# A change to a kernel

A Trainium2 kernel in raw Bass. Each change is traced through the code before it is run; then its result is given, and at the end why.

## The inputs

From the reference program:

~~~python
D_MODEL = 1024
BATCH = 1
SEQ = 512
DEPTH = 2
N_EVEN = (DEPTH + 1) // 2
N_ODD = DEPTH // 2
NORM_EPS = 1e-6
SSD_HEAD_DIM = 64
SSD_HEADS = 16
SSD_GROUPS = 2
SSD_HEADS_PER_GROUP = SSD_HEADS // SSD_GROUPS
SSD_STATE = 128
SSD_CHUNK = 128
CONV_WIDTH = 4
D_SSM = SSD_HEADS * SSD_HEAD_DIM
CONV_DIM = D_SSM + 2 * SSD_GROUPS * SSD_STATE
GLA_HEADS = 4
GLA_KEY_DIM = D_MODEL // 2
GLA_VAL_DIM = D_MODEL
GLA_HEAD_K = GLA_KEY_DIM // GLA_HEADS
GLA_HEAD_V = GLA_VAL_DIM // GLA_HEADS
GLA_GATE_RANK = 16
GLA_GATE_NORM = 16.0
GLA_CHUNK = 64
IN_SIZES = (D_SSM, CONV_DIM, SSD_HEADS, GLA_KEY_DIM, GLA_KEY_DIM, GLA_VAL_DIM, GLA_VAL_DIM, GLA_GATE_RANK)
IN_COLS = sum(IN_SIZES)
MIX_WIDTH = D_SSM + GLA_VAL_DIM
MLA_HEADS = 16
MLA_NOPE = 64
MLA_ROPE = 32
MLA_V = 64
MLA_Q_RANK = 384
MLA_KV_RANK = 256
ROPE_THETA = 10000.0
ATTN_BLOCK = 128
FFN_HIDDEN = -(-(8 * D_MODEL) // (3 * 256)) * 256
DEPTH_2 = 1
HG_HEADS = 8
HG_DK = 128
HG_DV = 128
HG_CHUNK = 64
RET_HEADS = 4
def setup_inputs(seed=0):
    out = dict(first_inputs(seed))
    for name, value in second_inputs(seed + 1).items():
        if name != "x":
            out[name + "_2"] = value
    return out
def setup_inputs(seed=0):
    import zlib
    import numpy as np
    out = dict(_drawn_inputs(seed))
    spreads = {}
    factors = {'ssd_norm': 2.933,
     'gla_norm': 3.985,
     'mix_norm_odd': 5.926,
     'q_lora_norm': 8.0,
     'kv_lora_norm': 6.973,
     'q_nope_norm': 8.0,
     'q_rope_norm': 8.0,
     'k_nope_norm': 8.0,
     'k_rope_norm': 8.0,
     'norm_mix_w_2': 3.226,
     'hg_norm_w_2': 24.043,
     'norm_ffn_w_2': 27.424,
     'final_norm_w_2': 7.752}
    for name, (base, spread) in spreads.items():
        noise = np.random.default_rng([zlib.crc32(name.encode()), seed]).standard_normal(out[name].shape)
        drawn = base * np.exp(spread * noise) if base else spread * noise
        out[name] = jnp.asarray(drawn.astype(out[name].dtype))
    for name, factor in factors.items():
        out[name] = (out[name] * factor).astype(out[name].dtype)
    return out
~~~

## The kernel

This version passes the check below. Parts that the changes do not touch are left out, as marked.

~~~python
import math
from contextlib import ExitStack, nullcontext
import numpy as np
import concourse.bass as bass
from concourse import mybir
F32 = mybir.dt.float32
F32R = mybir.dt.float32r
I32 = mybir.dt.int32
U32 = mybir.dt.uint32
ALU = mybir.AluOpType
ACT = mybir.ActivationFunctionType
AX = mybir.AxisListType
# ... lines 13 to 26 left out
        self.sem = ctx.enter_context(nc.semaphore(name))
        self.base = 0
    def at(self, n):
        return self.base + n
# ... lines 31 to 54 left out
    for name, top, low in (("q_sum_even", 1.5, 3.0), ("q_sum_odd", 3.0, 1.5)):
# ... lines 56 to 132 left out
        self.lo_done = tally("lo_done")
# ... lines 134 to 180 left out
        at, n = CONST_AT[name]
# ... lines 182 to 184 left out
    at = CONST_AT["ident"][0]
# ... lines 186 to 266 left out
    def low(self, dve, k):
        c = self.c
        dve.wait_ge(c.input_high.sem, c.input_high.at(k + 1))
        dve.scalar_tensor_tensor(c.h_lo[:, k, :], c.xT[:, k, :], self.weight(k), c.h_hi[:, k, :].bitcast(F32),
                                 ALU.mult, ALU.subtract).then_inc(c.input_low.sem, 1)
# ... lines 272 to 319 left out
    at = slice(SLOT, SLOT + width)
# ... lines 321 to 324 left out
    at = slice(SLOT, SLOT + width)
    pool.wait_ge(c.hi_done.sem, c.hi_done.at(2))
    pool.tensor_tensor(c.w_lo[:, at], c.ring[:, at], c.w_hi[:, at].bitcast(F32), ALU.subtract).then_inc(c.lo_done.sem, 1)
class Normal:
# ... lines 329 to 334 left out
        self.made, self.high, self.low, self.odd_low = c.normal_made, c.normal_high, c.normal_low, c.normal_odd_low
# ... lines 336 to 368 left out
        def low(k):
            dve.wait_ge(self.high.sem, self.high.at(k + 1))
            dve.tensor_tensor(self.lo(k), self.whole[:, k % 4, :], self.hi(k).bitcast(F32), ALU.subtract
                              ).then_inc(self.low.sem, 1)
# ... lines 373 to 385 left out
    def ready(self, pe, k):
        if k in self.BY_POOL:
            pe.wait_ge(self.odd_low.sem, self.odd_low.at(self.BY_POOL.index(k) + 1))
        else:
            pe.wait_ge(self.low.sem, self.low.at((0, 1, 2, 4, 6).index(k) + 1))
# ... lines 391 to 418 left out
        at = slice(s * SLOT, s * SLOT + piece.shape[1])
# ... lines 420 to 427 left out
        at = slice(k * P, (k + 1) * P)
# ... lines 429 to 853 left out
    def low(self, pool, m):
        c = self.c
        pool.wait_ge(c.hi_done.sem, c.hi_done.at(1 + m))
        pool.tensor_tensor(self.slot(c.w_lo, m), self.slot(c.ring, m), self.slot(c.w_hi, m).bitcast(F32), ALU.subtract
                           ).then_inc(c.lo_done.sem, 1)
# ... lines 859 to 908 left out
class FirstTiles:
# ... lines 910 to 926 left out
    def low(self, engine, k):
        engine.wait_ge(self.cut.sem, self.cut.at(k + 1))
        engine.tensor_tensor(self.lo(k), self.src(k), self.hi(k).bitcast(F32), ALU.subtract
                             ).then_inc((self.pool_lows if k in self.by_pool else self.lows).sem, 1)
    def products(self, pe, k, tiles=(0, 1)):
        c = self.c
        if k in self.by_pool:
            pe.wait_ge(self.pool_lows.sem, self.pool_lows.at(self.by_pool.index(k) + 1))
        else:
            pe.wait_ge(self.lows.sem, self.lows.at(self.by_vector.index(k) + 1))
        at = slice(k * P, (k + 1) * P)
# ... lines 938 to 1363 left out
def forget_attention(c, q, k, F, v, out, roots, gate, masks, masks_loaded, fill, first, block):
# ... lines 1365 to 1367 left out
    with ExitStack() as ctx:
# ... lines 1369 to 1403 left out
        with nullcontext(block):
# ... lines 1405 to 1565 left out
                        fill.silu_evicted(act, 3 + a)
                head_log(H - 4, 2)
                head_root(H - 4, 2)
                first.high(act, 0)
                keep_turn(H - 2)
                keep_turn(H - 1)
                outputs(H - 2)
                first.high(act, 1)
                outputs(H - 1)
                first.high(act, 2)
                first.high(act, 3)
                first.high(act, 4)
                sum_log(H - 2)
                sum_log(H - 1)
                head_root(H - 2, 2)
                for h in range(5, H):
                    first.high(act, h)
            @block.vector
            def _(dve):
                dve.sem_inc(c.bank_free.sem, 2)
                def decay(h, l):
                    if l == 0:
                        dve.wait_ge(diag_done.sem, diag_done.at(h + 1))
                        dve.tensor_tensor(q(h), q(h), F(h), ALU.mult).then_inc(q_made.sem, 1)
                        return
                    w = 2 ** (l - 1)
                    if l == 1:
                        dve.wait_ge(q_made.sem, q_made.at(h + 1))
                    else:
                        dve.wait_ge(moved.sem, moved.at(move(h, l - 1)))
                        dve.wait_ge(grown.sem, grown.at(growth(h, l - 1)))
                    if l <= MASKED:
                        dve.wait_ge(level_done.sem, level_done.at(level(h, l - 1)))
                    else:
                        dve.wait_ge(region_done.sem, region_done.at(region(h, l - 1)))
                    n = T // (2 * w)
                    by = products(h, w).rearrange("p (n x) -> p n x", x=2)
                    halves = lambda t: t.rearrange("p (n x w) -> p n x w", x=2, w=w)
                    for t, x in ((k(h), 0), (q(h), 1)):
                        dve.tensor_tensor(halves(t)[:, :, x, :], halves(t)[:, :, x, :],
                                          by[:, :, 1 - x].unsqueeze(2).broadcast_to([P, n, w]), ALU.mult).then_inc(moved.sem, 1)
                    dve.tensor_tensor(products(h, 2 * w), by[:, :, 0], by[:, :, 1], ALU.mult).then_inc(grown.sem, 1)
                def keep(h, l):
                    n = level(h, l) - 1
                    dve.wait_ge(level_done.sem, level_done.at(n + 1))
                    if n < 4:
                        dve.wait_ge(zeroed.sem, zeroed.at(1))
                        dve.wait_ge(masks_loaded.sem, masks_loaded.at(16))
                    if l == 0 and h >= 4:
                        dve.wait_ge(summed.sem, summed.at(h - 3))
                    masked(h, l, n % 2).then_inc(kept.sem, 1)
                def keep_base(h):
                    dve.wait_ge(region_done.sem, region_done.at(region(h, LV - 1)))
                    masked(h, MASKED, BASE[h % 2]).then_inc(base_kept.sem, 1)
                def masked(h, l, bank):
                    return dve.copy_predicated(A[:, h % 4, :].rearrange("p (n t) -> p n t", t=P),
                                               cut(masks, l).unsqueeze(1).broadcast_to([P, NCH, P]),
                                               c.ps[:, bank, :].rearrange("p (n t) -> p n t", t=P))
                def states(h):
                    if h >= 2:
                        dve.wait_ge(summed.sem, summed.at(h - 1))
                    dve.wait_ge(s_summed.sem, s_summed.at(h + 1))
                    for j in range(CARRY):
                        n = CARRY * h + j
                        bank = cut(c.ps[:, STATE[h], :], j)
                        if j:
                            dve.wait_ge(s_made.sem, s_made.at(n))
                            dve.scalar_tensor_tensor(S[:, h % 2, j, :], S[:, h % 2, j - 1, :], dec[:, h, j:j + 1], bank,
                                                     ALU.mult, ALU.add).then_inc(s_made.sem, 1)
                        else:
                            dve.tensor_copy(S[:, h % 2, 0, :], bank).then_inc(s_made.sem, 1)
                def last_gate(h):
                    dve.wait_ge(fill.curved.sem, fill.curved.at(h + 1))
                    dve.wait_ge(o_squared.sem, o_squared.at(h + 1))
                    dve.tensor_tensor(out(h), c.ps[:, OUT[h], :], gate(h), ALU.mult).then_inc(last_gated.sem, 1)
                def normal(h):
                    if h < H - 2:
                        dve.wait_ge(gated.sem, gated.at(h + 1))
                    else:
                        dve.wait_ge(last_gated.sem, last_gated.at(h - H + 3))
# ... lines 1646 to 1651 stand in the diff
                    for l in range(1, LV + 1):
                        for h in (a, a + 1):
                            if l <= MASKED:
                                keep(h, l - 1)
                            decay(h, l)
                            if l == LV:
                                keep_base(h)
                            if (h, l) == (H - 2, LV - 1):
                                normal(0)
                        if a and l in (2, 3):
# ... lines 1662 to 1667 stand in the diff
                normal(1)
                normal(2)
                first.low(dve, 1)
                last_gate(H - 2)
                normal(3)
                first.low(dve, 2)
                last_gate(H - 1)
                normal(4)
                first.low(dve, 3)
                normal(5)
                first.low(dve, 4)
                first.low(dve, 5)
                normal(6)
                normal(7)
                first.low(dve, 6)
                first.low(dve, 7)
            @block.gpsimd
            def _(pool):
                def gated_head(h):
                    pool.wait_ge(o_free.sem, o_free.at(h + 1))
                    pool.wait_ge(fill.curved.sem, fill.curved.at(h + 1))
                    pool.tensor_tensor(out(h), out(h), gate(h), ALU.mult).then_inc(gated.sem, 1)
                pool.sem_inc(c.lo_done.sem, 2)
# ... lines 1691 to 1702 stand in the diff
                gated_head(5)
                pool.wait_ge(base_kept.sem, base_kept.at(H))
                fill.low_both(pool)
    c.spend(1, zeroed)
    c.spend(H, diag_done, q_made, base_kept, turned, turn_kept, summed, o_squared, o_summed, o_log, o_rstd)
    c.spend(H - 2, sum_kept, o_free, gated)
    c.spend(2, last_gated)
    c.spend(H * MASKED, level_done, kept)
    c.spend(2 * H, region_done)
    c.spend(2 * H * LV, moved)
    c.spend(H * LV, grown)
    c.spend(H, s_summed)
    c.spend(CARRY * H, s_made)
    fill.close(direct=True, both=True)
class Decayed:
    def __init__(self, c, ctx, early, q, k, B):
        self.c, self.q, self.k, self.B = c, q, k, B
        self.across = c.sb(ctx, "k_across", [P, 4, T // 2])
        self.moved = c.sb(ctx, "moved", [P, 8, T])
        self.A = c.sb(ctx, "scores", [P, 2, T])
        self.later = c.sb(ctx, "later", [P, P], I32)
        self.dec = c.sb(ctx, "chunk_decay", [P, 4, NCH])
        self.E = c.sb(early, "decays", [P, 2, 2, T])
        self.gain = c.sb(early, "gains", [P, 3, 4, 8])
        tally = c.tally
        self.spread, self.grown, self.shrunk, self.gains_left, self.gains = (
            tally("spread"), tally("grown"), tally("shrunk"), tally("gains_left"), tally("gains"))
        self.decayed, self.carried, self.zeroed = tally("decayed"), tally("carried"), tally("zeroed")
    def kend(self, h):
        return self.moved[:, 2 * h, :]
    def qbegin(self, h):
        return self.moved[:, 2 * h + 1, :]
    def middles(self):
        return self.B[:].rearrange("p h (n w) -> p h n w", w=64)[:, :, :, 31]
    def vector(self, dve):
        B4 = self.B[:].rearrange("p h (j w) -> p h j w", w=P)
        mid = self.middles()
        def spread(h):
            if h >= 2:
                dve.wait_ge(self.decayed.sem, self.decayed.at(2 * (h - 1)))
            b = self.B[:, h, :].rearrange("p (n w) -> p n w", w=64)
            dve.tensor_tensor(self.E[:, h % 2, 0, :].rearrange("p (n w) -> p n w", w=64), b,
                              b[:, :, 31:32].broadcast_to([P, 8, 64]), ALU.subtract).then_inc(self.spread.sem, 1)
        def decay(h):
            q, k = self.q(h), self.k(h)
            dve.wait_ge(self.grown.sem, self.grown.at(h + 1))
            dve.scalar_tensor_tensor(q, q, 128.0 ** -0.5, self.E[:, h % 2, 1, :], ALU.mult, ALU.mult).then_inc(self.decayed.sem, 1)
            dve.wait_ge(self.shrunk.sem, self.shrunk.at(h + 1))
            dve.tensor_tensor(k, k, self.E[:, h % 2, 0, :], ALU.mult).then_inc(self.decayed.sem, 1)
        spread(0)
        spread(1)
        dve.tensor_tensor(self.gain[:, 0, :, :].rearrange("p h (j x) -> p h j x", x=2),
                          B4[:, :, :, P - 1].unsqueeze(3).broadcast_to([P, 4, NCH, 2]),
                          mid.rearrange("p h (j x) -> p h j x", x=2), ALU.subtract).then_inc(self.gains_left.sem, 1)
        dve.tensor_tensor(self.gain[:, 1, :, 0:4], mid[:, :, 1:8:2], mid[:, :, 0:8:2], ALU.subtract).then_inc(self.gains_left.sem, 1)
        dve.memset(self.A[:], 0.0).then_inc(self.zeroed.sem, 1)
        dve.tensor_copy(self.later[:], self.c.tri).then_inc(self.zeroed.sem, 1)
        for h in range(4):
            decay(h)
            if h + 2 < 4:
                spread(h + 2)
    def carry(self, dve):
        for h in range(4):
            def by(to, of, gain):
                n = gain.shape[1]
                dve.tensor_tensor(to.rearrange("p (n w) -> p n w", w=64), of, gain.unsqueeze(2).broadcast_to([P, n, 64]),
                                  ALU.mult).then_inc(self.carried.sem, 1)
            dve.wait_ge(self.decayed.sem, self.decayed.at(2 * h + 2))
            dve.wait_ge(self.gains.sem, self.gains.at(3))
            halves = self.k(h).rearrange("p (n w) -> p n w", w=64)
            by(self.kend(h), halves, self.gain[:, 0, h, :])
            by(self.across[:, h, :], halves[:, 0:8:2, :], self.gain[:, 1, h, 0:4])
            by(self.qbegin(h), self.q(h).rearrange("p (n w) -> p n w", w=64), self.gain[:, 2, h, :])
        dve.wait_ge(self.carried.sem, self.carried.at(12))
    def steps(self):
        def exps(h):
            def step(act):
                act.wait_ge(self.spread.sem, self.spread.at(h + 1))
                if h >= 2:
                    act.wait_ge(self.decayed.sem, self.decayed.at(2 * (h - 1)))
# ... lines 1783 to 2067 left out
    fill.close(direct=True, both=True)
# ... lines 2069 to 2073 left out
        self.low = c.sb(ctx, "gk_low", [P, 4, T])
# ... lines 2075 to 2105 left out
        c, low = self.c, self.low
# ... lines 2107 to 2270 left out
                    def low(p, m):
                            u, at = m % 2, slice((2 * (m % 2) + m // 2) * D, (2 * (m % 2) + m // 2 + 1) * D)
                            pool.wait_ge(c.hi_done.sem, c.hi_done.at(1 + m) + p * 4)
                            pool.tensor_tensor(c.w_lo[:, at], c.ring[:, u * SLOT:u * SLOT + D], c.w_hi[:, at].bitcast(F32),
                                               ALU.subtract).then_inc(c.lo_done.sem, 1)
# ... lines 2276 to 2424 left out
                def low(p):
                    at = slice(p % 2 * SLOT, p % 2 * SLOT + pieces[p].shape[1])
                    pool.wait_ge(c.hi_done.sem, c.hi_done.at(p + 1))
                    pool.tensor_tensor(c.w_lo[:, at], c.ring[:, at], c.w_hi[:, at].bitcast(F32), ALU.subtract
                                       ).then_inc(c.lo_done.sem, 1)
# ... lines 2430 to 3095 left out
    def low(self, dve, t):
        dve.wait_ge(self.high_made.sem, self.high_made.at(t + 1))
        dve.tensor_tensor(self.lo(t), self.whole[:, t % 4, :], self.hi(t).bitcast(F32), ALU.subtract
                          ).then_inc(self.low_made.sem, 1)
# ... lines 3100 to 3135 left out
    def low(self, dve, k):
        dve.wait_ge(self.high_made.sem, self.high_made.at(k + 1))
        dve.tensor_tensor(self.lo(k), self.a(k), self.hi(k).bitcast(F32), ALU.subtract).then_inc(self.low_made.sem, 1)
# ... lines 3139 to 3233 left out
LOW = -3e38
# ... lines 3235 to 3247 left out
def top16(dve, values, alt, out_v, out_i):
    return [lambda n: dve.max(out_v(n)[:, 0:8], values(n)),
            lambda n: dve.max_index(out_i(n)[:, 0:8], out_v(n)[:, 0:8], values(n)),
            lambda n: dve.match_replace(alt(n), out_v(n)[:, 0:8], values(n), LOW),
# ... lines 3252 to 3276 left out
def peer_stream(c, hh, hl, out):
    nc, d = c.nc, c.dram
    w = d["w_peer_q"]
    with ExitStack() as ctx:
# ... lines 3281 to 3358 left out
        with nc.Block() as block:
# ... lines 3360 to 3576 left out
                def low(m, i):
                    pool.wait_ge(c.hi_done.sem, c.hi_done.at(1) + m)
                    pool.tensor_tensor(at_slot(c.w_lo, i), at_slot(c.ring, i), at_slot(c.w_hi, i).bitcast(F32), ALU.subtract
                                       ).then_inc(c.lo_done.sem, 1)
# ... lines 3581 to 3735 left out
            def _(dve):
# ... lines 3737 to 3750 left out
                def choose(t):
                    ch.link(dve.tensor_copy(tf[:, t].rearrange("p m k -> p (m k)"), ti[:, t].rearrange("p m k -> p (m k)")))
                    def index(s):
                        return (tf[:, t].rearrange("p (h s) m -> p h s m", s=2)[:, :, s, :].unsqueeze(2)
                                .broadcast_to([P, 8, K16, K16]))
                    def pick(s):
                        return hot[:, s, :, :].rearrange("p (h k) m -> p h k m", k=K16)
                    Lanes(ch, 2).run([
# ... lines 3759 to 3764 left out
                        lambda s: dve.tensor_tensor(pick(s), pick(s), index(s), ALU.mult),
# ... lines 3766 to 3830 left out
                def low(n, i):
                    dve.wait_ge(weight_hi_done.sem, weight_hi_done.at(1) + n)
                    dve.tensor_tensor(weight_lo[:, i, :], act_in[:, i, :], weight_hi[:, i, :].bitcast(F32), ALU.subtract
                                      ).then_inc(weight_lo_done.sem, 1)
# ... lines 3835 to 4004 left out
~~~

## The check

Each version is built for the chip and then run in the instruction-level simulator with its race detector on. The run must end, and the outputs must be finite and agree with the reference within bounds. A version can fail by a data race, a semaphore race, a deadlock, NaN or inf, wrong values, a read of memory that it has not written, or a refusal by the build. The simulator fills memory that was never written with NaN and refuses most reads of bytes that still belong to an earlier tile.

## Change 1, to the kernel above

~~~diff
--- before.py
+++ after.py
@@ -1646,6 +1646,7 @@
                     dve.wait_ge(o_rstd.sem, o_rstd.at(h + 1))
                     first.normal(dve, h)
                 EVICT = ((0, 3), (0, 5), (0, 7), (2, 4), (2, 7), (4, 4), (4, 7), (6, 4))
+                LOW = ((0, 4), (0, 6), (2, 2), (2, 6), (4, 2), (4, 6))
                 for a in range(0, H, 2):
                     decay(a, 0)
                     decay(a + 1, 0)
@@ -1662,6 +1663,10 @@
                             states(a + l - 4)
                         if (a, l) in EVICT:
                             fill.evict(dve, EVICT.index((a, l)))
+                        if (a, l) in LOW:
+                            m = LOW.index((a, l)) + 2
+                            dve.wait_ge(c.lo_done.sem, c.lo_done.at(2 + m))
+                            fill.low(dve, m)
                 states(H - 2)
                 states(H - 1)
                 first.low(dve, 0)
@@ -1691,12 +1696,8 @@
                 pool.memset(A[:], 0.0).then_inc(zeroed.sem, 1)
                 fill.low(pool, 0)
                 fill.low(pool, 1)
-                for m in range(2, 6):
-                    fill.low(pool, m)
                 gated_head(0)
                 gated_head(1)
-                fill.low(pool, 6)
-                fill.low(pool, 7)
                 gated_head(2)
                 gated_head(3)
                 gated_head(4)
~~~

### Trace

1. Hunks in order.
 - Hunk 1 adds the local tuple `LOW`, six `(a, l)` pairs, in the vector block.
 - Hunk 2 adds, after `fill.evict`, a DVE wait on `c.lo_done` and `fill.low(dve, m)`. It reads `c.ring` and `c.w_hi`, writes `c.w_lo`, waits on `hi_done` and increments `lo_done`.
 - Hunk 3 removes Pool's lows 2 to 7; `low(pool, 0)`, `low(pool, 1)`, six `gated_head` calls and `fill.low_both(pool)` remain.

2. Does each low still run exactly once? `gated_head(0)` to `gated_head(5)` against `c.spend(H - 2, sum_kept, o_free, gated)` gives H = 8, so a = 0, 2, 4, 6. `LOW.index` runs 0..5, so m = 2..7. `EVICT` already holds l = 7, and `range(1, LV + 1)` visits it, so l = 2, 4 and 6 exist. In loop order: (0,4) m=2, (0,6) m=3, (2,2) m=4, (2,6) m=5, (4,2) m=6, (4,6) m=7. That is eight lows with Pool's two, and the `lo_done` total stays the same.

3. Can a `lo_done` wait be met by different increments, now that two engines raise it? Relative to its base, Pool gives 2 by `sem_inc(c.lo_done.sem, 2)`, then low 0 makes 3 and low 1 makes 4. DVE for m=2 waits at(4), which needs all of Pool's. Its low makes 5; m=3 waits at(5) and makes 6; m=5 waits at(7) and makes 8; m=7 waits at(9) and makes 10. Each increment is preceded by a wait on all earlier ones, so each value has one author.

4. Can Pool's `fill.low_both` raise `lo_done` before DVE's m=7? Before it stands `pool.wait_ge(base_kept.sem, base_kept.at(H))`. The eighth `base_kept` comes from `keep_base(7)` at (6, LV), after (4,6) in DVE's order. Queue order alone need not prove completion. Evict 7 at (6,4) lies between: it takes the product of piece 7, which needs low 7. The internals of `evict` and the PE block are left out. The data path low 7, product 7, evict 7, then `keep_base(7)` supports the order, and the Trainium skill's "VectorE: DVE Perf Modes" page gives in-order starts behind a pipeline flush.

5. Is `w_lo` free and are `ring` and `w_hi` filled when DVE writes? `low` first does `wait_ge(c.hi_done.sem, c.hi_done.at(1 + m))`; m=2 waits for 3, m=7 for 8. Before low 2 Pool had only a memset, a `sem_inc` and lows 0 and 1, with no other data wait. So protection against the products of m-2 came through `hi_done`, which carries to DVE equally. The overwrite of low m-2's slot is ordered by the new `lo_done` wait: low 2 waits for low 0, and low 3 for low 1. That closes the write-after-write across engines.

6. Does moving Pool's gated heads earlier expose anything? `gated_head(0)` waits `o_free.at(1)` and `fill.curved.at(1)`, its data conditions; `gated_head(2)` waits 3 and 3. It touches `out(h)` and `gate(h)`, not the weight slots. The removed lows carried only `hi_done` waits for weight pieces. Each head keeps its own pair of waits, which closes this as far as the printed lines go.

7. Can DVE deadlock at a new wait? Evict m must follow low m: low 2 (0,4) precedes evict 2 (0,7); 3 (0,6) precedes (2,4); 4 (2,2) precedes (2,7); 5 (2,6) precedes (4,4); 6 (4,2) precedes (4,7); 7 (4,6) precedes (6,4). Must low m have evict m-2 behind it? Evict 0 (0,3) precedes low 2; evict 1 (0,5) precedes low 3; evict 2 (0,7) precedes low 4; evict 3 (2,4) precedes low 5; evict 4 (2,7) precedes low 6; evict 5 (4,4) precedes low 7. With `dve.sem_inc(c.bank_free.sem, 2)`, banks do not close a cycle. The places of the highs on ACT and of the products on PE are left out; a product of m placed before level work that DVE needs to reach its low would hang. No printed line shows one.

8. Operands and names: `low(self, pool, m)` uses its engine argument only for a wait and `tensor_tensor`. `FirstTiles.low` on DVE has the same fp32 subtract form with a bitcast. All operands are SBUF tiles. Two SBUF inputs starting in different quadrants would be a hazard by the skill; these are full-height slots. The local `LOW` shadows `LOW = -3e38` only within this block, whose uses are the added lines. `m` feeds no printed closure there.

9. The riskiest new access is DVE's write of `w_lo` for m=2 beside Pool's earlier lows; `lo_done.at(2 + m)` together with `hi_done.at(1 + m)` closes it. The remaining doubt is a cycle through the unseen ACT and PE order. The forecast is a pass, with deadlock the likeliest failure.

Verdict before the run: it passes the check (chance of passing: 75 in 100).

### Result

The version passed the check.

## Why change 1 passed

A near version failed with a semaphore race:

~~~text
SemaphoreRace: DVE (I-11164) increments semaphore 110:lo_done from 248 to 249 and is not ordered after SP (I-10089)'s wait for it >= 248, which can be met by Pool (I-11674) (incremented it to 248) and also by this update: on hardware the wait may pass after either.
~~~

From that version to this one:

~~~diff
--- before.py
+++ after.py
@@ -1665,5 +1665,7 @@
                             fill.evict(dve, EVICT.index((a, l)))
                         if (a, l) in LOW:
-                            fill.low(dve, LOW.index((a, l)) + 2)
+                            m = LOW.index((a, l)) + 2
+                            dve.wait_ge(c.lo_done.sem, c.lo_done.at(2 + m))
+                            fill.low(dve, m)
                 states(H - 2)
                 states(H - 1)
~~~

The weak point is the first hand-over of `lo_done` from Pool to DVE. Pool adds 2, then low 0 makes 3 and low 1 makes 4, relative to the base. DVE's first low is m=2, at `(0, 4)`. The added line `dve.wait_ge(c.lo_done.sem, c.lo_done.at(2 + m))` makes it wait for 4, so its step from 4 to 5 cannot come before Pool's step to 4. Later DVE lows follow DVE's own increments.

The near version lacked that line: it had only `fill.low(dve, LOW.index((a, l)) + 2)`, whose own wait, if it is the printed `low(self, pool, m)`, is on `hi_done` alone. The message has DVE going from 248 to 249, while SP's wait for 248 can be met by Pool's increment to 248 and also by DVE's update. Likely 248 is at(4) and the DVE update is low 2, which puts the base at 244; SP's wait is likely a refill of the ring, but that line is not printed.

The rule comes from the message and the repair: an increment that a wait did not count, but that could meet it instead, must be ordered after that wait, or after the increments that the wait counted. At the other end, Pool's `fill.low_both(pool)` stands behind `base_kept.at(H)`, which follows DVE's last low. The simulator's pass settles nothing about the chip.

The trace in hindsight. Step 3 decided it, with the right values: at(4) for m=2, then 5 after that low. One sentence in it is false: "Each increment is preceded by a wait on all earlier ones". The printed `low` waits only on `hi_done`, so Pool's lows 0 and 1 have no such wait; they follow one another on one engine, and the added wait stands before DVE's six lows only. The step did not name SP, the waiter in the near version's message.

Steps 4, 5 and 7 rested partly on left-out lines: the inside of `evict`, the PE and ACT order, and the protection by `hi_done`. Step 8 took the printed `low(self, pool, m)` to be `fill.low`, whose class header is left out. The pass settles the deadlock doubt of step 7 in the simulator.

To carry over. When some increments of one shared semaphore move to a second engine, check at each hand-over that the new engine waits for the old engine's last count before its own first increment, or that this increment is ordered after every wait for that count, since another queue's wait may otherwise be met by either.
